# Moving the expert-input row store ahead of the layer-norm gain and bias, and applying gain and bias when the gathered rows are turned

A Trainium2 kernel in raw Bass, reviewed for correctness before it was run.

## The reference

~~~python
import jax, jax.numpy as jnp
from jax import lax
import numpy as np
D_MODEL = 1024
BATCH = 1
SEQ = 512
DEPTH = 1
N_MIXERS = 2
D_RNN = 1280
LRU_BLOCKS = 16
LRU_BLOCK_W = D_RNN // LRU_BLOCKS
CONV_W = 4
LRU_C = 8.0
N_HEADS = 16
N_KV_HEADS = 4
HEAD_DIM = 64
GROUP = N_HEADS // N_KV_HEADS
WINDOW = 128
ATT_BLOCK = WINDOW
Q_DIM = N_HEADS * HEAD_DIM
KV_DIM = N_KV_HEADS * HEAD_DIM
QKV_DIM = Q_DIM + 2 * KV_DIM
N_GROUPS = 4
EXPERTS_PER_GROUP = 8
N_EXPERTS = N_GROUPS * EXPERTS_PER_GROUP
TOP_K = 2
D_EXPERT = 512
MOE_BLOCK = 128
ALPHA = (2 * DEPTH) ** 0.25
BETA = (8 * DEPTH) ** -0.25
LN_EPS = 1e-5
N_REC_LAYERS = (DEPTH + N_MIXERS - 1) // N_MIXERS
N_ATT_LAYERS = DEPTH // N_MIXERS
def layer_norm(x, g, b):
    xf = x.astype(jnp.float32)
    mu = jnp.mean(xf, axis=-1, keepdims=True)
    xc = xf - mu
    var = jnp.mean(xc * xc, axis=-1, keepdims=True)
    y = xc * lax.rsqrt(var + LN_EPS) * g.astype(jnp.float32) + b.astype(jnp.float32)
    return y.astype(x.dtype)
def _linear_recurrence_combine(c1, c2):
    a1, b1 = c1
    a2, b2 = c2
    return a1 * a2, a2 * b1 + b2
def rglru_block(x, w_in, conv_w, conv_b, w_r, b_r, w_i, b_i, lam, w_out):
    B, S, _ = x.shape
    gate, xr = jnp.split(x @ w_in, 2, axis=-1)
    xp = jnp.pad(xr, ((0, 0), (CONV_W - 1, 0), (0, 0)))
    xc = conv_b + sum(xp[:, k:k + S] * conv_w[k] for k in range(CONV_W))
    xb = xc.reshape(B, S, LRU_BLOCKS, LRU_BLOCK_W)
    r = jax.nn.sigmoid(jnp.einsum('bsnk,nkj->bsnj', xb, w_r).reshape(B, S, D_RNN) + b_r)
    i = jax.nn.sigmoid(jnp.einsum('bsnk,nkj->bsnj', xb, w_i).reshape(B, S, D_RNN) + b_i)
    log_a = -LRU_C * r.astype(jnp.float32) * jax.nn.softplus(-lam.astype(jnp.float32))
    a = jnp.exp(log_a)
    u = jnp.sqrt(-jnp.expm1(2.0 * log_a)) * (i * xc).astype(jnp.float32)
    _, h = lax.associative_scan(_linear_recurrence_combine, (a, u), axis=1)
    y = h.astype(x.dtype) * jax.nn.gelu(gate)
    return y @ w_out
def alibi_slopes():
    return 2.0 ** (-8.0 * jnp.arange(1, N_HEADS + 1, dtype=jnp.float32) / N_HEADS)
def _with_prev_block(t):
    prev = jnp.concatenate([jnp.zeros_like(t[:, :1]), t[:, :-1]], axis=1)
    return jnp.concatenate([prev, t], axis=2)
def swa_sink_alibi(x, w_qkv, sinks, w_o):
    B, S, _ = x.shape
    NB = S // ATT_BLOCK
    qkv = x @ w_qkv
    q = qkv[..., :Q_DIM].reshape(B, NB, ATT_BLOCK, N_KV_HEADS, GROUP, HEAD_DIM) * (HEAD_DIM ** -0.5)
    k = qkv[..., Q_DIM:Q_DIM + KV_DIM].reshape(B, NB, ATT_BLOCK, N_KV_HEADS, HEAD_DIM)
    v = qkv[..., Q_DIM + KV_DIM:].reshape(B, NB, ATT_BLOCK, N_KV_HEADS, HEAD_DIM)
    kk = _with_prev_block(k)
    vv = _with_prev_block(v)
    s = jnp.einsum('bnqkgd,bnskd->bnkgqs', q, kk).astype(jnp.float32)
    qi = jnp.arange(ATT_BLOCK)[:, None]
    sj = jnp.arange(2 * ATT_BLOCK)[None, :]
    dist = qi - sj + ATT_BLOCK
    valid = (dist >= 0) & (dist < WINDOW)
    not_before_start = (jnp.arange(NB)[:, None, None] > 0) | (sj[None] >= ATT_BLOCK)
    mask = valid[None] & not_before_start
    slopes = alibi_slopes().reshape(N_KV_HEADS, GROUP)
    s = s - slopes[:, :, None, None] * dist.astype(jnp.float32)
    s = jnp.where(mask[None, :, None, None], s, -jnp.inf)
    sink = sinks.astype(jnp.float32).reshape(N_KV_HEADS, GROUP)[None, None, :, :, None, None]
    m = jnp.maximum(jnp.max(s, axis=-1, keepdims=True), sink)
    p = jnp.exp(s - m)
    denom = jnp.sum(p, axis=-1, keepdims=True) + jnp.exp(sink - m)
    o = jnp.einsum('bnkgqs,bnskd->bnqkgd', (p / denom).astype(x.dtype), vv)
    return o.reshape(B, S, Q_DIM) @ w_o
def hier_moe(x, w_rg, b_rg, w_re, b_re, w1, w3, w2):
    B, S, D = x.shape
    T = B * S
    TK = T * TOP_K
    xf = x.reshape(T, D)
    g_logits = (xf @ w_rg + b_rg).astype(jnp.float32)
    g_idx = jnp.argmax(g_logits, axis=-1)
    g_gate = jnp.take_along_axis(jax.nn.softmax(g_logits, axis=-1), g_idx[:, None], axis=1)
    e_logits = (xf @ w_re + b_re).astype(jnp.float32).reshape(T, N_GROUPS, EXPERTS_PER_GROUP)
    e_in_group = jnp.take_along_axis(e_logits, g_idx[:, None, None], axis=1)[:, 0]
    top_v, top_i = lax.top_k(e_in_group, TOP_K)
    gates = jax.nn.softmax(top_v, axis=-1) * g_gate
    expert = g_idx[:, None] * EXPERTS_PER_GROUP + top_i
    flat_e = expert.reshape(TK)
    order = jnp.argsort(flat_e)
    sorted_e = flat_e[order]
    counts = jnp.bincount(flat_e, length=N_EXPERTS)
    padded = ((counts + MOE_BLOCK - 1) // MOE_BLOCK) * MOE_BLOCK
    starts = jnp.cumsum(counts) - counts
    pends = jnp.cumsum(padded)
    pstarts = pends - padded
    dest = pstarts[sorted_e] + (jnp.arange(TK) - starts[sorted_e])
    slot_dest = jnp.zeros_like(dest).at[order].set(dest)
    n_blocks = -(-(TK + N_EXPERTS * (MOE_BLOCK - 1)) // MOE_BLOCK)
    n_rows = n_blocks * MOE_BLOCK
    xbuf = jnp.zeros((n_rows, D), x.dtype).at[slot_dest].set(jnp.repeat(xf, TOP_K, axis=0))
    block_start = jnp.arange(n_blocks) * MOE_BLOCK
    block_e = jnp.minimum(jnp.sum(block_start[:, None] >= pends[None, :], axis=1), N_EXPERTS - 1)
    def expert_block(args):
        xb, e = args
        hdn = jax.nn.silu(xb @ w1[e]) * (xb @ w3[e])
        return hdn @ w2[e]
    ybuf = lax.map(expert_block, (xbuf.reshape(n_blocks, MOE_BLOCK, D), block_e)).reshape(n_rows, D)
    y_slots = ybuf[slot_dest].reshape(T, TOP_K, D)
    out = jnp.einsum('tk,tkd->td', gates.astype(x.dtype), y_slots)
    return out.reshape(B, S, D)
def first_inputs(seed: int = 0) -> dict:
    key = jax.random.key(seed)
    ks = jax.random.split(key, 24)
    def nrm(k, shape, scale):
        return jax.random.normal(k, shape, jnp.float32) * scale
    x = nrm(ks[0], (BATCH, SEQ, D_MODEL), 1.0)
    rec_w_in = nrm(ks[1], (N_REC_LAYERS, D_MODEL, 2 * D_RNN), D_MODEL ** -0.5)
    rec_conv_w = nrm(ks[2], (N_REC_LAYERS, CONV_W, D_RNN), CONV_W ** -0.5)
    rec_conv_b = nrm(ks[3], (N_REC_LAYERS, D_RNN), 0.01)
    rec_w_r = nrm(ks[4], (N_REC_LAYERS, LRU_BLOCKS, LRU_BLOCK_W, LRU_BLOCK_W), LRU_BLOCK_W ** -0.5)
    rec_b_r = nrm(ks[5], (N_REC_LAYERS, D_RNN), 0.01)
    rec_w_i = nrm(ks[6], (N_REC_LAYERS, LRU_BLOCKS, LRU_BLOCK_W, LRU_BLOCK_W), LRU_BLOCK_W ** -0.5)
    rec_b_i = nrm(ks[7], (N_REC_LAYERS, D_RNN), 0.01)
    a_c = jax.random.uniform(ks[8], (N_REC_LAYERS, D_RNN), jnp.float32, minval=0.9, maxval=0.999)
    a0 = a_c ** (1.0 / LRU_C)
    rec_lambda = jnp.log(a0) - jnp.log1p(-a0)
    rec_w_out = nrm(ks[9], (N_REC_LAYERS, D_RNN, D_MODEL), BETA * D_RNN ** -0.5)
    col_scale = jnp.concatenate([jnp.ones((Q_DIM + KV_DIM,), jnp.float32), jnp.full((KV_DIM,), BETA, jnp.float32)])
    att_w_qkv = nrm(ks[10], (N_ATT_LAYERS, D_MODEL, QKV_DIM), D_MODEL ** -0.5) * col_scale
    att_sinks = nrm(ks[11], (N_ATT_LAYERS, N_HEADS), 0.5)
    att_w_o = nrm(ks[12], (N_ATT_LAYERS, Q_DIM, D_MODEL), BETA * Q_DIM ** -0.5)
    moe_w_group = nrm(ks[13], (DEPTH, D_MODEL, N_GROUPS), D_MODEL ** -0.5)
    moe_b_group = nrm(ks[14], (DEPTH, N_GROUPS), 0.01)
    moe_w_expert = nrm(ks[15], (DEPTH, D_MODEL, N_EXPERTS), D_MODEL ** -0.5)
    moe_b_expert = nrm(ks[16], (DEPTH, N_EXPERTS), 0.01)
    moe_w1 = nrm(ks[17], (DEPTH, N_EXPERTS, D_MODEL, D_EXPERT), D_MODEL ** -0.5)
    moe_w3 = nrm(ks[18], (DEPTH, N_EXPERTS, D_MODEL, D_EXPERT), D_MODEL ** -0.5)
    moe_w2 = nrm(ks[19], (DEPTH, N_EXPERTS, D_EXPERT, D_MODEL), BETA * D_EXPERT ** -0.5)
    ln_g = 1.0 + nrm(ks[20], (DEPTH, 2, D_MODEL), 0.02)
    ln_b = nrm(ks[21], (DEPTH, 2, D_MODEL), 0.02)
    return {'x': x, 'rec_w_in': rec_w_in, 'rec_conv_w': rec_conv_w, 'rec_conv_b': rec_conv_b,
            'rec_w_r': rec_w_r, 'rec_b_r': rec_b_r, 'rec_w_i': rec_w_i, 'rec_b_i': rec_b_i,
            'rec_lambda': rec_lambda, 'rec_w_out': rec_w_out, 'att_w_qkv': att_w_qkv,
            'att_sinks': att_sinks, 'att_w_o': att_w_o, 'moe_w_group': moe_w_group,
            'moe_b_group': moe_b_group, 'moe_w_expert': moe_w_expert, 'moe_b_expert': moe_b_expert,
            'moe_w1': moe_w1, 'moe_w3': moe_w3, 'moe_w2': moe_w2, 'ln_g': ln_g, 'ln_b': ln_b}
def first_block(x, rec_w_in, rec_conv_w, rec_conv_b, rec_w_r, rec_b_r, rec_w_i, rec_b_i, rec_lambda,
              rec_w_out, att_w_qkv, att_sinks, att_w_o, moe_w_group, moe_b_group, moe_w_expert,
              moe_b_expert, moe_w1, moe_w3, moe_w2, ln_g, ln_b):
    for layer in range(DEPTH):
        j = layer // N_MIXERS
        if layer % N_MIXERS == 0:
            h = rglru_block(x, rec_w_in[j], rec_conv_w[j], rec_conv_b[j], rec_w_r[j], rec_b_r[j],
                            rec_w_i[j], rec_b_i[j], rec_lambda[j], rec_w_out[j])
        else:
            h = swa_sink_alibi(x, att_w_qkv[j], att_sinks[j], att_w_o[j])
        x = layer_norm(ALPHA * x + h, ln_g[layer, 0], ln_b[layer, 0])
        f = hier_moe(x, moe_w_group[layer], moe_b_group[layer], moe_w_expert[layer], moe_b_expert[layer],
                     moe_w1[layer], moe_w3[layer], moe_w2[layer])
        x = layer_norm(ALPHA * x + f, ln_g[layer, 1], ln_b[layer, 1])
    return x
DEPTH_2 = 2
FOURIER_WIDTH = 512
FOURIER_GROUP = FOURIER_WIDTH // N_GROUPS
CONV_WIDTH = 512
CONV_K = 3
POOL_WIDTH = 512
POOL_GROUP = POOL_WIDTH // N_GROUPS
POOL_WINDOWS = (2, 4, 8, 16)
OUT_GROUP = D_MODEL // N_GROUPS
N_BRANCHES = 3
D_FF = 2816
EPS = 1e-6
OFF_F = 0
OFF_B = OFF_F + FOURIER_WIDTH
OFF_C = OFF_B + CONV_WIDTH
OFF_V = OFF_C + CONV_WIDTH
OFF_P = OFF_V + CONV_WIDTH
OFF_G = OFF_P + POOL_WIDTH
IN_WIDTH = OFF_G + N_BRANCHES * D_MODEL
def rmsnorm(x, g):
    xf = x.astype(jnp.float32)
    y = xf * lax.rsqrt(jnp.mean(xf * xf, axis=-1, keepdims=True) + EPS)
    return (y * g.astype(jnp.float32)).astype(x.dtype)
def swiglu(h, w1, w3, w2):
    return (jax.nn.silu(h @ w1) * (h @ w3)) @ w2
def fourier_mix(u, w_map):
    b, s, _ = u.shape
    ug = u.reshape(b, s, N_GROUPS, FOURIER_GROUP).astype(jnp.float32)
    f = jnp.fft.fftn(ug, axes=(1, 3), norm="ortho").real.astype(u.dtype)
    y = jnp.einsum("bsgc,gcd->bsgd", f, w_map)
    return y.reshape(b, s, D_MODEL)
def short_conv(bg, cg, v, w_conv, w_out):
    z = cg * v
    zp = jnp.pad(z, ((0, 0), (1, 1), (0, 0)))
    conv = w_conv[0] * zp[:, :-2] + w_conv[1] * zp[:, 1:-1] + w_conv[2] * zp[:, 2:]
    return (bg * conv) @ w_out
def pool_mix(u, w_map, scale):
    s = u.shape[1]
    t = jnp.arange(s, dtype=jnp.float32)
    outs = []
    for i, w in enumerate(POOL_WINDOWS):
        half = w // 2
        ug = u[..., i * POOL_GROUP:(i + 1) * POOL_GROUP].astype(jnp.float32)
        cs = jnp.pad(jnp.cumsum(ug, axis=1), ((0, 0), (1, 0), (0, 0)))
        padded = jnp.pad(cs, ((0, 0), (half, half), (0, 0)), mode="edge")
        win = padded[:, w:w + s] - padded[:, :s]
        count = jnp.minimum(t + half, float(s)) - jnp.maximum(t - half, 0.0)
        pooled = win / count[None, :, None] - ug
        outs.append(pooled.astype(u.dtype) @ w_map[i])
    return jnp.concatenate(outs, axis=-1) * scale
def second_inputs(seed: int = 0) -> dict:
    key = jax.random.key(seed)
    ks = jax.random.split(key, 20)
    f32 = jnp.float32
    def nrm(k, shape, fan_in):
        return jax.random.normal(k, shape, f32) * (fan_in ** -0.5)
    def gain(k, shape):
        return 1.0 + 0.02 * jax.random.normal(k, shape, f32)
    L, D = DEPTH_2, D_MODEL
    return {
        "x": jax.random.normal(ks[0], (BATCH, SEQ, D), f32),
        "g_ffn1": gain(ks[1], (L, D)),
        "w1_a": nrm(ks[2], (L, D, D_FF), D),
        "w3_a": nrm(ks[3], (L, D, D_FF), D),
        "w2_a": nrm(ks[4], (L, D_FF, D), D_FF),
        "g_mix": gain(ks[5], (L, D)),
        "w_in": nrm(ks[6], (L, D, IN_WIDTH), D),
        "w_fourier": nrm(ks[7], (L, N_GROUPS, FOURIER_GROUP, OUT_GROUP), FOURIER_GROUP),
        "w_conv": nrm(ks[8], (L, CONV_K, CONV_WIDTH), CONV_K),
        "w_conv_out": nrm(ks[9], (L, CONV_WIDTH, D), CONV_WIDTH),
        "w_pool": nrm(ks[10], (L, N_GROUPS, POOL_GROUP, OUT_GROUP), POOL_GROUP),
        "pool_scale": gain(ks[11], (L, D)),
        "w_o": nrm(ks[12], (L, D, D), D),
        "g_ffn2": gain(ks[13], (L, D)),
        "w1_b": nrm(ks[14], (L, D, D_FF), D),
        "w3_b": nrm(ks[15], (L, D, D_FF), D),
        "w2_b": nrm(ks[16], (L, D_FF, D), D_FF),
        "g_final": gain(ks[17], (D,)),
    }
def second_block(x, g_ffn1, w1_a, w3_a, w2_a, g_mix, w_in, w_fourier, w_conv, w_conv_out,
              w_pool, pool_scale, w_o, g_ffn2, w1_b, w3_b, w2_b, g_final):
    b, s, d = x.shape
    for l in range(DEPTH_2):
        h = rmsnorm(x, g_ffn1[l])
        x = x + 0.5 * swiglu(h, w1_a[l], w3_a[l], w2_a[l])
        h = rmsnorm(x, g_mix[l])
        p = h @ w_in[l]
        gates = jax.nn.sigmoid(p[..., OFF_G:].astype(jnp.float32)).astype(x.dtype)
        gates = gates.reshape(b, s, N_BRANCHES, d)
        y_f = fourier_mix(p[..., OFF_F:OFF_B], w_fourier[l])
        y_c = short_conv(p[..., OFF_B:OFF_C], p[..., OFF_C:OFF_V], p[..., OFF_V:OFF_P],
                         w_conv[l], w_conv_out[l])
        y_p = pool_mix(p[..., OFF_P:OFF_G], w_pool[l], pool_scale[l])
        merged = gates[:, :, 0] * y_f + gates[:, :, 1] * y_c + gates[:, :, 2] * y_p
        x = x + merged @ w_o[l]
        h = rmsnorm(x, g_ffn2[l])
        x = x + 0.5 * swiglu(h, w1_b[l], w3_b[l], w2_b[l])
    return rmsnorm(x, g_final)
def setup_inputs(seed=0):
    out = dict(first_inputs(seed))
    for name, value in second_inputs(seed + 1).items():
        if name != "x":
            out[name + "_2"] = value
    return out
def reference(
    x, rec_w_in, rec_conv_w, rec_conv_b, rec_w_r, rec_b_r, rec_w_i, rec_b_i, rec_lambda,
    rec_w_out, att_w_qkv, att_sinks, att_w_o, moe_w_group, moe_b_group, moe_w_expert,
    moe_b_expert, moe_w1, moe_w3, moe_w2, ln_g, ln_b, g_ffn1_2, w1_a_2, w3_a_2, w2_a_2, g_mix_2,
    w_in_2, w_fourier_2, w_conv_2, w_conv_out_2, w_pool_2, pool_scale_2, w_o_2, g_ffn2_2,
    w1_b_2, w3_b_2, w2_b_2, g_final_2,
):
    x = first_block(
        x, rec_w_in, rec_conv_w, rec_conv_b, rec_w_r, rec_b_r, rec_w_i, rec_b_i, rec_lambda,
        rec_w_out, att_w_qkv, att_sinks, att_w_o, moe_w_group, moe_b_group, moe_w_expert,
        moe_b_expert, moe_w1, moe_w3, moe_w2, ln_g, ln_b,
    )
    return second_block(
        x, g_ffn1_2, w1_a_2, w3_a_2, w2_a_2, g_mix_2, w_in_2, w_fourier_2, w_conv_2,
        w_conv_out_2, w_pool_2, pool_scale_2, w_o_2, g_ffn2_2, w1_b_2, w3_b_2, w2_b_2,
        g_final_2,
    )
_drawn_inputs = setup_inputs
def setup_inputs(seed=0):
    import zlib
    import numpy as np
    out = dict(_drawn_inputs(seed))
    spreads = {}
    factors = {'rec_b_r': 25.311,
     'rec_b_i': 22.874,
     'moe_b_group': 5.355,
     'moe_b_expert': 4.321,
     'g_ffn1_2': 4.136,
     'pool_scale_2': 22.042,
     'g_ffn2_2': 34.131,
     'g_final_2': 22.911,
     'g_mix_2': 3.591}
    for name, (base, spread) in spreads.items():
        noise = np.random.default_rng([zlib.crc32(name.encode()), seed]).standard_normal(out[name].shape)
        drawn = base * np.exp(spread * noise) if base else spread * noise
        out[name] = __import__('jax').numpy.asarray(drawn.astype(out[name].dtype))
    for name, factor in factors.items():
        out[name] = (out[name] * factor).astype(out[name].dtype)
    return out
~~~

## The kernel before

This version passed the check below.

Parts that the change does not touch are left out, as marked.

~~~python
from contextlib import ExitStack
import concourse.bass as bass
from concourse import mybir
F32 = mybir.dt.float32
F32R = mybir.dt.float32r
BF16 = mybir.dt.bfloat16
U32 = mybir.dt.uint32
ALU = mybir.AluOpType
ACT = mybir.ActivationFunctionType
AX_X = mybir.AxisListType.X
P = 128
T = 512
D = 1024
TT = T // P
DT = D // P
R = 1280
RT = R // P
LRU_BLOCKS = 16
LRU_W = R // LRU_BLOCKS
CONV_W = 4
NG = 4
EPG = 8
NE = NG * EPG
FE = 512
FET = FE // P
FF = 2816
FFT = FF // P
LAYERS = 2
ALPHA = 2.0 ** 0.25
LN_EPS = 1e-5
RMS_EPS = 1e-6
W = 1024
FIRST = P // 2
NPAIR = NE // 2
EXTRA = 2 * T // (FIRST + 1)
FULL = -(-(T - FIRST) // P)
NBLK = NPAIR + EXTRA
BIG = 1e30
IN_F, IN_B, IN_C, IN_V, IN_P, IN_G = 0, 4, 8, 12, 16, 20
QUARTER = P // 2
# ... lines 41 to 43 left out
BD_PARTS = [(i, j, h) for j in range(RT) for h in range(2) for i in gate_inputs(j, h)]
PARAM_GROUPS = [("conv_w", CONV_W * RT), ("conv_b", RT), ("b_r", RT), ("b_i", RT), ("lam", RT),
# ... lines 46 to 48 left out
PCOL = {}
NPAR = 0
# ... lines 51 to 53 left out
C_IDENT = 0
C_UPPER = C_IDENT + P
C_IOTA = C_UPPER + P
C_GRANK = C_IOTA + P
C_ERANK = C_GRANK + TT * NG
C_EPAIR = C_ERANK + TT * NE
C_EROW = C_EPAIR + TT * NE
C_SLOT = C_EROW + TT * NE
C_REST = C_SLOT + 2 * TT
C_ROW4 = C_REST + 2 * TT
C_EDGE = C_ROW4 + 1
NCONST = C_EDGE + 32
N_COS = T // 2 + 2
DFT_CHUNKS = [(0, [(0, T, 0), (1, N_COS, 0)]),
              (T + N_COS, [(2, N_COS, 0), (2, T // 2, T // 2), (3, T // 2, T // 2)])]
LOOK = 3
NRAW, NLATE, NSPLIT = 5, 1, 4
UNIT = 2 * W
NMORE, NOVER, NTOP, EARLY = 8, 4, 2, 5
NPAIRED = NRAW // 2
HALVES = 2
PER_PAIR = 2 * HALVES * 3
UNITS = PER_PAIR * NPAIR
RING = 7
BEHIND = 3
PAIR_F, PAIR_A, PAIR_M, PAIR_C, PAIR_P = 0, 4, 4, 12, 16
HALF = T // 2
KH = DT // 2
UP = FFT // 2
CHUNKS = UP // 2
TILES = [j + h * KH for j in range(KH) for h in range(2)]
N_REC = 3 * RT
BY_TOKEN = 3
SOFTPLUS_STEPS = 24
# ... lines 88 to 281 left out
SIGNALS = """acc ahi alo av b_act b_dve b_pe b_rows b_weight bd c11 c12 c21 c22 cba cbc cbm cbp cg cleared cm cntok cv cvr cvv
# ... lines 283 to 286 left out
def build(nc, io):
    with ExitStack() as ctx:
        def sb(name, shape, dt=F32, into=None):
            return (into or ctx).enter_context(nc.sbuf_tensor(name, shape, dt))
        s = {name: ctx.enter_context(nc.semaphore("s_" + name)) for name in SIGNALS}
        s_raw = [ctx.enter_context(nc.semaphore(f"s_raw{i}")) for i in range(NRAW + NMORE + NOVER + NTOP + NLATE)]
        s_xt = s_raw[NRAW:NRAW + 4]
        s_gather = [ctx.enter_context(nc.semaphore(f"s_gather{i}")) for i in range(2)]
        s_sum = [ctx.enter_context(nc.semaphore(f"s_sum{i}")) for i in range(4)]
        bank = [ctx.enter_context(nc.psum_tensor(f"bank{i}", [P, 512], F32)) for i in range(8)]
# ... lines 297 to 407 left out
        x1_dram = nc.dram_tensor("x1_rows", (T, D), F32, kind="Internal").ap()
# ... lines 409 to 412 left out
        iota = consts[:, C_IOTA:C_IOTA + P]
        def par(name, k=0):
            c = PCOL[name] + k
            return params[:, c:c + 1]
# ... lines 417 to 419 left out
        NCH = len(blocks)
# ... lines 421 to 474 left out
        GLO_FF = [2 * UP * i + 24 * ((i + 1) // 2) for i in range(2 * LAYERS)]
        MIX_ORDER = [("u", 0), ("u", 1), ("u", 2), ("u", 3), ("c", 0), ("c", 1), ("p", 0), ("c", 2), ("f", 0), ("f", 1),
                     ("f", 2), ("f", 3), ("p", 1), ("c", 3), ("p", 2), ("p", 3)] + [("m", j) for j in range(DT)]
        GLO_MIX = [{key: 2 * UP * (2 * l + 1) + 24 * l + n + 1 for n, key in enumerate(MIX_ORDER)} for l in range(LAYERS)]
        Z_ORDER = ["c0", "c1", "p0", "c2", "p1", "c3", "p2", "p3"]
        Z_FREE = {"c0": -2, "c1": -1, "p0": 0, "c2": 2, "p1": 1, "c3": 4, "p2": 3, "p3": 5}
        GAINS = []
# ... lines 482 to 485 left out
        FORMS = [p % 3 != 1 for p in range(6)]
# ... lines 487 to 489 left out
        XF = [(0, 1), (1, 3), (3, 5), (5, 7)]
# ... lines 491 to 529 left out
        def tensor_program(e):
# ... lines 531 to 593 left out
            def turn(tt):
                e.wait_ge(s["xn"], tt + 1)
                for half in range(2):
                    b = free_bank(("turn", tt, half))
                    transpose4(lambda n: x_tok[:, tt, (4 * half + n) * P:(4 * half + n + 1) * P], b).then_inc(s["turn"], 1)
            for k in range(RT - BY_TOKEN):
                for tt in range(TT):
                    out_terms(k, tt)
            e.wait_ge(s["par"], 32)
            for tt in range(TT):
                for k in range(RT - BY_TOKEN, RT):
# ... lines 605 to 656 left out
            def up(n):
                for m, name in enumerate(("moe1", "moe3")):
                    b = free_bank(("up", n, m))
                    for v in range(HALVES):
                        w = [unit(name, 2 * n + h, v) for h in range(2)]
                        if m == 0 and v == 0:
                            e.wait_ge(s["xea"], n + 1)
                            e.wait_ge(s["xev"], n + 1)
                        for kk in range(4):
                            k = 4 * v + kk
# ... lines 667 to 729 left out
            with e.If(more != 0):
                e.wait_ge(s["cba"], 2 * TT * NPAIR - TT)
                e.wait_ge(s["cbc"], TT)
                for x in range(EXTRA):
                    e.wait_ge(s["b_rows"], 16 * (x + 1))
                    if x >= 1:
                        e.wait_ge(s["b_act"], 6 * x)
                        e.wait_ge(s["b_dve"], 12 * x)
                    for half in range(2):
                        transpose4(lambda q: xe[:, 0, (4 * half + q) * P:(4 * half + q + 1) * P], bank[half]) \
                            .then_inc(s["b_pe"], 1)
                    e.wait_ge(s["b_act"], 6 * x + 2)
                    for m in range(2):
                        for q in range(4):
# ... lines 744 to 749 left out
                    e.wait_ge(s["b_dve"], 12 * x + 2)
                    transpose4(lambda q: hd[:, 0, q * P:(q + 1) * P], bank[4]).then_inc(s["b_pe"], 1)
                    e.wait_ge(s["b_act"], 6 * x + 4)
                    for q in range(FET):
                        e.wait_ge(s["b_weight"], 16 * (12 * x + 8 + q + 1))
# ... lines 755 to 758 left out
                    for i in range(2 * TT):
                        tt, half = combined(0)[i]
                        e.wait_ge(s["b_dve"], 12 * x + half + 3)
                        if half:
                            e.wait_ge(s["b_act"], 6 * x + 6)
                        to, o = hoh[:, 0, tt * P:(tt + 1) * P], slice(half * T, (half + 1) * T)
                        e.matmul(bank[i][:, :] if i < 5 else bank[12 - i][:, :], to, ye_lo[:, 0, o], start=True, stop=False)
# ... lines 766 to 1072 left out
        def scalar_program(e):
            made = [0]
            def high(c):
                while made[0] <= min(c, NCH - 1):
# ... lines 1077 to 1087 left out
                    if k >= NSPLIT:
                        e.wait_ge(*released(k - NSPLIT))
                    e.activation(split_of(k)[0], source_of(k), ACT.Copy).then_inc(s["hi"], 1)
                    made[0] += 1
            def weights(c):
                while made[0] <= min(c + LOOK, (N_REC if c < N_REC else NCH) - 1) and blocks[made[0]][0] != "S":
                    high(made[0])
            weights(-LOOK)
            e.dma_start(params[:, :], io["params"]).then_inc(s["par"], 16)
            e.dma_start(consts[:, :], io["consts"]).then_inc(s["par"], 16)
            for k in range(DT):
                if k % 2 == 0:
                    e.wait_ge(s_xt[k // 2], 16)
                e.activation(x_hi[:, k, :], hs[:, k, :], ACT.Copy).then_inc(s["xhi"], 1)
            c8, minus_c8 = lamw[:, 7, :], lamw[:, 0, :]
            def recur(j):
                r = j % 2
                e.wait_ge(s["ri"], 2 * j + 1)
                if j >= 2:
                    e.wait_ge(s["av"], j - 1)
                e.activation(rg[:, r, :], bank_of(("r", j))[:, :], ACT.Sigmoid, bias=par("b_r", j)).then_inc(s["sg"], 1)
                e.wait_ge(s["ri"], 2 * j + 2)
                if j >= 2:
                    e.wait_ge(s["hh"], j - 1)
                e.activation(ig[:, r, :], bank_of(("i", j))[:, :], ACT.Sigmoid, bias=par("b_i", j)).then_inc(s["sg"], 1)
                e.wait_ge(s["sg"], 2 * j + 1)
                if j == 0:
                    e.wait_ge(s["spp"], SOFTPLUS_STEPS)
                if j >= 2:
                    e.wait_ge(s["mvp"], j - 1)
                e.activation(th[:, r, :], rg[:, r, :], ACT.Tanh, scale=c8[:, j:j + 1]).then_inc(s["th"], 1)
                e.activation(av[:, r, :], rg[:, r, :], ACT.Exp, scale=minus_c8[:, j:j + 1]).then_inc(s["av"], 1)
            def recur_root(j):
                e.wait_ge(s["mvp"], j + 1)
                e.activation(mv[:, j % 2, :], mv[:, j % 2, :], ACT.Sqrt).then_inc(s["rt1"], 1)
            def split_y(j):
                e.wait_ge(s["yy"], j + 1)
                if j >= RT - DT:
                    e.wait_ge(s["used"], 2 * RT)
                e.activation(x_hi[:, (DT + j) % RT, :], hs[:, j, :], ACT.Copy).then_inc(s["yhi"], 1)
            for j in range(RT):
                weights(j)
# ... lines 1130 to 1132 left out
                if j >= 2:
                    e.wait_ge(s["cv"], CONV_W * (j - 1))
                e.activation(xrp[:, j % 2, CONV_W - 1:], bank_of(("in", j))[:, :], ACT.Copy).then_inc(s["xr"], 1)
                if j == 0:
                    e.dma_start(bd[:, :, :], io["bd"]).then_inc(s["bd"], 16)
                    e.dma_start(x_tok[:, :, :], io["x"]).then_inc(s["xin"], 16)
                    e.wait_ge(s["par"], 32)
                    e.activation(lamw[:, 0, :], params[:, PCOL["lam"]:PCOL["lam"] + RT], ACT.Abs).then_inc(s["spa"], 1)
                    e.wait_ge(s["spa"], 1)
                    e.activation(lamw[:, 1, :], lamw[:, 0, :], ACT.Exp, scale=-1.0).then_inc(s["spa"], 1)
                if j >= BEHIND:
                    recur(j - BEHIND)
# ... lines 1145 to 1161 left out
            e.wait_ge(s["used"], 2 * RT + 2)
            e.dma_start(wr[:, :, :], io["wr"]).then_inc(s["router"], 16)
            e.dma_start(br[:, :], io["br"]).then_inc(s["router"], 16)
            def deviation(tt):
                e.wait_ge(s["stt"], 4 * tt + 4)
                e.activation(st[:, tt, 15:16], st[:, tt, 14:15], ACT.Sqrt).then_inc(s["sd"], 1)
            def turned(tt, half):
                e.wait_ge(s["turn"], 2 * tt + half + 1)
                b = bank_of(("turn", tt, half))
                for n in range(4):
                    k = 4 * half + n
                    e.activation(x1T[:, k, tt * P:(tt + 1) * P], b[:, n * P:(n + 1) * P], ACT.Identity,
                                 scale=par("ln_g", k), bias=par("ln_b", k)).then_inc(s["x1t"], 1)
            deviation(0)
            deviation(1)
            turned(0, 0)
            turned(0, 1)
            deviation(2)
            turned(1, 0)
            deviation(3)
            turned(1, 1)
            turned(2, 0)
            turned(2, 1)
            turned(3, 0)
            for tt in range(TT):
                for half in range(2):
                    e.wait_ge(s["turn"], 2 * TT + 2 * tt + half + 1)
                    e.activation(x_tok[:, tt, half * T:(half + 1) * T], bank_of(("back", tt, half))[:, :], ACT.Copy) \
                        .then_inc(s["x1g"], 1)
                e.wait_ge(s["x1g"], 2 * tt + 2)
                e.dma_start(x1_dram[tt * P:(tt + 1) * P, :], x_tok[:, tt, :]).then_inc(s["x1d"], 16)
            e.wait_ge(s["gat"], 1)
            e.activation(rt[:, 4, :, 0:NG], rt[:, 3, :, 0:NG], ACT.Exp).then_inc(s["gex"], 1)
            e.wait_ge(s["gat"], 2)
            e.activation(sm[:, 8, :], sm[:, 7, :], ACT.Exp).then_inc(s["gex"], 1)
            def x_turn(n):
                e.wait_ge(s["xtn"], 2 * n + 1)
                if n >= 2:
                    e.wait_ge(*expert_done("moe3", 2 * n - 3, HALVES - 1))
                e.activation(xeT[:, n % 2, 0:T], bank_of(("xt", n, 0))[:, :], ACT.Copy).then_inc(s["xea"], 1)
            def up(n):
                e.wait_ge(*expert_done("moe1", 2 * n + 1, HALVES - 1))
                if n >= 2:
                    e.wait_ge(s["hd"], n - 1)
                e.activation(sil[:, n % 2, :], bank_of(("up", n, 0))[:, :], ACT.Silu).then_inc(s["sil"], 1)
                if n + 1 < NPAIR:
                    x_turn(n + 1)
            def h_turn(n):
                e.wait_ge(s["htn"], n + 1)
                if n >= 2:
                    e.wait_ge(*expert_done("moe2", 2 * n - 3, HALVES - 1))
                e.activation(hT[:, n % 2, :], bank_of(("ht", n))[:, :], ACT.Copy).then_inc(s["htc"], 1)
            def down(n):
                e.wait_ge(s["dnm"], n + 1)
                e.wait_ge(s["lgc"], 5)
                if n >= 1:
                    e.wait_ge(s["cbm"], 2 * TT * n)
                for half in range(2):
                    if half:
                        e.wait_ge(*expert_done("moe2", 2 * n + 1, HALVES - 1))
                    e.activation(ye_hi[:, 0, half * T:(half + 1) * T], bank_of(("dn", n, half))[:, :], ACT.Copy,
                                 scale=gtab[:, n:n + 1]).then_inc(s["yea"], 1)
            x_turn(0)
            for n in range(NPAIR + 1):
                if n < NPAIR:
                    up(n)
                if n >= 1:
# ... lines 1229 to 1232 left out
            more = e.value_load(cnt[0:1, 0:1], min_val=0, max_val=EXTRA)
            e.wait_ge(s["mu"], UNITS)
            high(at["AB", 0, 0, 0])
            e.wait_ge(s["xtn"], 2 * NPAIR)
            for q in range(TT):
                e.wait_ge(s["cbm"], 2 * TT * (NPAIR - 1) + TT + q + 1)
                e.activation(xe[:, q // 2, q % 2 * T:q % 2 * T + T], bank_of(("cb", NPAIR - 1, TT + q))[:, :], ACT.Copy) \
                    .then_inc(s["cbc"], 1)
            high(at["AB", 0, 0, 1])
            def deviation_of(tt):
                e.wait_ge(s["stt"], 4 * TT + 4 * tt + 4)
                e.activation(st[:, tt, 15:16], st[:, tt, 14:15], ACT.Sqrt).then_inc(s["sd"], 1)
            def normed(a):
                e.wait_ge(s["srec"], TT + 2 * a + 2)
                e.activation(x_n[:, a, :], x_tok[:, a, :], ACT.Identity, scale=st[:, a, 16:17], bias=st[:, a, 17:18]) \
                    .then_inc(s["xn2"], 1)
            deviation_of(0)
            deviation_of(1)
            normed(0)
            deviation_of(2)
            normed(1)
            normed(2)
            deviation_of(3)
            with e.If(more != 0):
                for x in range(EXTRA):
                    for half in range(2):
                        e.wait_ge(s["b_pe"], 23 * x + half + 1)
                        e.activation(xeT[:, 0, half * T:(half + 1) * T], bank[half][:, :], ACT.Copy).then_inc(s["b_act"], 1)
                    e.wait_ge(s["b_pe"], 23 * x + 6)
                    e.activation(sil[:, 0, :], bank[2][:, :], ACT.Silu).then_inc(s["b_act"], 1)
                    e.wait_ge(s["b_pe"], 23 * x + 11)
                    e.activation(hT[:, 0, :], bank[4][:, :], ACT.Copy).then_inc(s["b_act"], 1)
                    e.wait_ge(s["b_pe"], 23 * x + 15)
                    for half in range(2):
                        e.activation(ye_hi[:, 0, half * T:(half + 1) * T], bank[5 + half][:, :], ACT.Copy,
                                     scale=gtab[:, NPAIR + x:NPAIR + x + 1]).then_inc(s["b_act"], 1)
                for tt in range(TT):
                    e.wait_ge(s["b_dve"], 12 * EXTRA + 4 * tt + 4)
                    e.activation(st[:, tt, 15:16], st[:, tt, 14:15], ACT.Sqrt).then_inc(s["b_act"], 1)
                e.wait_ge(s["b_dve"], 12 * EXTRA + 6 * TT)
            def square(p, n):
                j = TILES[n]
                if n == 0:
                    e.activation(rsq[:, :], xT[:, j, :], ACT.Square).then_inc(s["sqr"], 1)
                else:
                    if n >= 3:
                        e.wait_ge(s["acc"], ACC0[p] + n - 2)
                    e.activation(sq[:, n % 2, :], xT[:, j, :], ACT.Square).then_inc(s["sqr"], 1)
                if p == 6 and n == 4:
                    e.activation(rcol[:, 0:1], ones[:, 0:1], ACT.Sqrt)
            def finish(p, n, name, count):
                j = TILES[n]
                e.wait_ge(s[name], count)
                if GAINS[p] is None:
                    square(p, n)
                    return
                if not FORMS[p]:
                    e.activation(xg_hi[:, j, :], xT[:, j, :], ACT.Copy, scale=par(*GAINS[p][j])).then_inc(s["xgh"], 1)
                    square(p, n)
                    return
                k, f = n // 2, XGF0[p] + 6 * (n // 2)
                t = ft[:, k % 2, :, :]
                if n % 2 == 0:
                    e.wait_ge(s["xgf"], f + 1)
                    e.activation(xf_hi[:, k, 0:HALF], t[:, 0, 0:HALF], ACT.Copy, scale=-1.0).then_inc(s["xgh"], 1)
                    square(p, n)
                    return
                e.wait_ge(s["xgf"], f + 3)
                e.activation(xf_hi[:, k, HALF:3 * HALF], t[:, 1, :], ACT.Copy).then_inc(s["xgh"], 1)
                e.wait_ge(s["xgf"], f + 5)
                e.activation(xf_hi[:, k, 3 * HALF:5 * HALF], t[:, 2, :], ACT.Copy).then_inc(s["xgh"], 1)
                e.wait_ge(s["xgf"], f + 6)
                e.activation(xf_hi[:, k, 5 * HALF:7 * HALF], t[:, 3, :], ACT.Copy).then_inc(s["xgh"], 1)
                square(p, n)
            def stream(n):
                if n < DT:
                    j = TILES[n]
                    e.wait_ge(s["fin"], n + 1)
                    e.activation(xT[:, j, :], bank_of(("fin", n))[:, :], ACT.Identity,
                                 scale=par("ln_g", DT + j), bias=par("ln_b", DT + j)).then_inc(s["fta"], 1)
            def first_high(k, form, of, width):
                t = ft[:, k % 2, :, :].rearrange("p a n -> p (a n)")
                e.wait_ge(s["xgf"], 6 * k + (1, 3, 5, 6)[of])
                e.activation(xf_hi[:, k, form * HALF:form * HALF + width], t[:, of * T:of * T + width], ACT.Copy,
                             scale=1.0 if of else -1.0).then_inc(s["xgh"], 1)
            stream(0)
            stream(1)
# ... lines 1320 to 1333 left out
            def split(g, src):
                e.activation(pair_of(g)[0], src, ACT.Copy).then_inc(s["ghi"], 1)
            def up_act(n):
                for h in range(2):
                    e.wait_ge(s["uu"], 2 * n + 1 + h)
                    e.activation(uu[:, n % UP % 2, h, :], uu[:, n % UP % 2, h, :], ACT.Silu).then_inc(s["sl"], 1)
            def up_split(n):
                j = n % UP
                for h in range(2):
                    e.wait_ge(s["mm"], 2 * n + 1 + h)
                    e.activation(g_hi[:, hidden(j) + 2 * h, :], vv[:, n % UP % 2, h, :], ACT.Copy).then_inc(s["ghi"], 1)
            def take(n, key, step, which):
                for m in range(2):
                    e.wait_ge(s["pr"], 14 * n + step + m)
                    if n >= 1:
                        e.wait_ge(s[("c11", "c12", "c22")[which]], 2 * n - 1 + m)
                    e.activation(snap[:, m, which, :], bank_of((key, n, m))[:, 0:HALF], ACT.Copy).then_inc(s["snap"], 1)
            def high_e(n):
                for m in range(2):
                    i, j = n // UP, n % UP
                    e.wait_ge(s["wsum"], 4 * n + 3 + m)
                    if n >= 1:
                        e.wait_ge(s["pr"], 14 * (n - 1) + 11 + m)
                    e.activation(e_hi[:, m, :], up_raw(i, j, m, 0)[:, T:W], ACT.Copy).then_inc(s["ehi"], 1)
            def swiglu(i):
                p = ff_pass(i)
# ... lines 1360 to 1392 left out
            def mixers(l):
# ... lines 1394 to 1403 left out
                def pool_branch(i):
# ... lines 1405 to 1408 left out
                    e.wait_ge(s["zf"], 8 * l + Z_FREE[f"p{i}"] + 1)
                    e.activation(z[:, half:half + T], tmp[:, i % 2, :], ACT.Copy).then_inc(s["pz"], 1)
                    e.wait_ge(s["pp"], 4 * l + i + 1)
                    split(PAIR_P + i, tmp[:, 2 + i % 2, :])
# ... lines 1413 to 1420 left out
                for r in range(8):
                    e.wait_ge(*((s["tsm"], 7 * l + r + 1) if r < 7 else released(at["dft_c", l])))
                    e.activation(pair_of(PAIR_A + r)[0], bank_of(("ts", l, r))[:, :], ACT.Copy).then_inc(s["ahi"], 1)
                conv_end(0)
                conv_branch(1)
# ... lines 1426 to 1431 left out
                for g in range(4):
# ... lines 1433 to 1436 left out
                    if g >= 2:
                        e.wait_ge(s["tmf"], 4 * l + g - 1)
                    e.activation(tmp[:, q, :], bank_of(("tm", l, g))[:, :], ACT.Copy).then_inc(s["tmc"], 1)
                    e.wait_ge(s["tmf"], 4 * l + g + 1)
                    split(PAIR_F + g, tmp[:, 2 + q, :])
# ... lines 1442 to 1470 left out
        def pool_program(e):
# ... lines 1472 to 1485 left out
            def softplus():
                L = [lamw[:, i, :] for i in range(8)]
# ... lines 1488 to 1507 left out
                    e.wait_ge(s["un"], j - 1)
                e.tensor_tensor(mv[:, r, :], av[:, r, :], av[:, r, :], ALU.mult).then_inc(s["sq"], 1)
                e.wait_ge(s["sg"], 2 * j + 2)
                e.wait_ge(s["cv"], CONV_W * (j + 1))
                e.tensor_tensor(ig[:, r, :], ig[:, r, :], xc[:, j, :], ALU.mult).then_inc(s["ix"], 1)
            for j in range(RT):
                weights(j)
                if j == 0:
                    softplus()
                if j >= BEHIND:
                    recur(j - BEHIND)
            for j in range(RT):
                weights(RT + j)
                if j < BEHIND:
                    recur(RT - BEHIND + j)
            for k in range(RT):
                weights(2 * RT + k)
            def gather(n):
                if n == 0:
                    e.wait_ge(s["idx"], 3)
                    e.wait_ge(s["rows"], 1)
                    e.wait_ge(s["x1d"], 16 * TT)
                if n >= 2:
                    e.wait_ge(s["xtn"], 2 * n - 2)
                e.indirect_dma_start(
                    xe[:, n % 2, :], None, x1_dram, bass.IndirectOffsetOnAxis(ap=gidx[:, n:n + 1], axis=0),
                    bounds_check=T - 1, oob_is_err=False).then_inc(s_gather[n % 2], 16)
            e.wait_ge(s["turn"], 4 * TT)
            e.memset(xe[:, :, :], 0.0).then_inc(s["rows"], 1)
            gather(0)
            gather(1)
            for tt in range(TT):
                e.tensor_scalar(x_tok[:, tt, :], x_tok[:, tt, :], ALPHA, 1.0, ALU.mult, ALU.mult).then_inc(s["rows"], 1)
            for n in range(2, NPAIR - 1):
                gather(n)
            e.wait_ge(s["cntok"], 1)
            more = e.value_load(cnt[0:1, 0:1], min_val=0, max_val=EXTRA)
            gather(NPAIR - 1)
            e.wait_ge(s["cba"], 2 * TT * (NPAIR - 1))
            for q in range(TT):
                x = x_tok[:, TT // 2 + q // 2, q % 2 * T:q % 2 * T + T]
                e.wait_ge(s["cbc"], q + 1)
                e.tensor_tensor(x, x, xe[:, q // 2, q % 2 * T:q % 2 * T + T], ALU.add).then_inc(s["cbp"], 1)
            def first_low(key):
                c = at[key]
                hi, lo = split_of(c)
                e.wait_ge(s["hi"], c + 1)
                e.tensor_tensor(lo, source_of(c), hi.bitcast(F32), ALU.subtract).then_inc(s["lo_pool"], 1)
            first_low(("AB", 0, 0, 0))
            first_low(("AB", 0, 0, 1))
            with e.If(more != 0):
                e.wait_ge(s["mu"], UNITS)
                e.wait_ge(s["cbp"], TT)
                e.memset(o_raw, 0.0).then_inc(s["rows"], 1)
                e.wait_ge(s["rows"], TT + 2)
                for x in range(EXTRA):
                    if x >= 1:
                        e.wait_ge(s["b_pe"], 23 * x - 21)
                    e.indirect_dma_start(
                        xe[:, 0, :], None, x1_dram, bass.IndirectOffsetOnAxis(ap=gidx[:, NPAIR + x:NPAIR + x + 1], axis=0),
                        bounds_check=T - 1, oob_is_err=False).then_inc(s["b_rows"], 16)
                    for n, (name, q) in enumerate([("moe1", q) for q in range(4)] + [("moe3", q) for q in range(4)]
# ... lines 1570 to 1652 left out
        def vector_program(e):
# ... lines 1654 to 1684 left out
            def conv(j):
                e.wait_ge(s["xr"], j + 1)
                if j == 0:
                    e.wait_ge(s["par"], 32)
                e.tensor_scalar(xc[:, j, :], xrp[:, j % 2, 0:T], par("conv_w", j), par("conv_b", j),
                                ALU.mult, ALU.add).then_inc(s["cv"], 1)
# ... lines 1691 to 1743 left out
            for tt in range(TT + 1):
# ... lines 1745 to 1755 left out
                if tt >= 1:
# ... lines 1757 to 1760 left out
                    e.tensor_scalar(x_tok[:, a, :], x_tok[:, a, :], st[:, a, 12:13], st[:, a, 16:17],
                                    ALU.subtract, ALU.mult).then_inc(s["xn"], 1)
            e.memset(ones_b[:, :], 1.0)
            e.tensor_copy(upper_b[:, :], upper)
# ... lines 1765 to 1770 left out
            e.wait_ge(s["router"], 32)
            e.tensor_scalar(lgT[:, :], bank[7][0:NG + NE, :], br[:, :], None, ALU.add).then_inc(s["lgc"], 1)
            e.wait_ge(s["lgm"], TT + 1)
            e.tensor_copy(lg[:, :, :], bank_of("lgt")[:, 0:TT * (NG + NE)].rearrange("p (a n) -> p a n", a=TT)) \
                .then_inc(s["lgc"], 1)
            e.wait_ge(s["lgc"], 2)
            S = lambda n: sm[:, n, :]
# ... lines 1778 to 1785 left out
            G = lambda n: rt[:, n, :, 0:NG]
# ... lines 1787 to 1819 left out
            C = lambda n: rt[:, 12, n, :]
            D_ = lambda n: rt[:, 13, n, :]
# ... lines 1822 to 1829 left out
            RANK, PAIR, START, BLOCK, ROW = (place[:, n, :] for n in range(5))
# ... lines 1831 to 1864 left out
                consts[:, C_REST:C_REST + 2 * TT].unsqueeze(2).to_broadcast([P, 2 * TT, NBLK]), ALU.mult).then_inc(s["idx"], 1)
            Tb = lambda n: tabs[:, n, :]
            e.wait_ge(s["tbm"], 1)
            e.tensor_scalar(Tb(0), bank_of("table")[:, 0:NBLK], 1.0, None, ALU.subtract).then_inc(s["lgc"], 1)
            e.wait_ge(s["lgc"], 4)
            step(e.tensor_scalar(Tb(1), Tb(0), 0.0, float(8 * T), ALU.is_lt, ALU.mult))
            step(e.tensor_tensor(Tb(2), Tb(0), Tb(1), ALU.add))
            e.tensor_copy(gidx[:, :], Tb(2)).then_inc(s["idx"], 1)
            e.wait_ge(s["gex"], 2)
            step(e.tensor_reduce(S(2), G(4), AX_X, ALU.add))
            step(e.reciprocal(S(3), S(2)))
            step(e.tensor_scalar(S(9), S(8), 1.0, None, ALU.add))
            step(e.reciprocal(S(10), S(9)))
            step(e.tensor_tensor(S(11), S(10), S(3), ALU.mult))
            e.tensor_tensor(S(12), S(11), S(8), ALU.mult).then_inc(s["gat"], 1)
            e.tensor_copy(cnt[:, :], C(3)[:, NE - 1:NE]).then_inc(s["cntok"], 1)
            earlier = rt[:, 5:9, :, :].rearrange("p k a n -> p (k a) n")[:, 0:EXTRA, :]
            step(e.tensor_tensor(earlier, C(3).unsqueeze(1).to_broadcast([P, EXTRA, NE]),
                                 iota[:, 0:EXTRA].unsqueeze(2).to_broadcast([P, EXTRA, NE]), ALU.is_le))
            step(e.tensor_reduce(wix[:, :, 0], earlier, AX_X, ALU.add))
            step(e.tensor_scalar(wix[:, :, 0], wix[:, :, 0], float(4 * P), consts[:, C_ROW4:C_ROW4 + 1], ALU.mult, ALU.add))
            step(e.tensor_tensor(widx[:, :, :], wix[:, :, :].to_broadcast([P, EXTRA, 4]),
                                 iota[:, 0:4].unsqueeze(1).to_broadcast([P, EXTRA, 4]), ALU.add))
            def x_turn(n):
                e.wait_ge(s["xtn"], 2 * n + 2)
                if n >= 2:
                    e.wait_ge(*expert_done("moe3", 2 * n - 3, HALVES - 1))
                e.tensor_copy(xeT[:, n % 2, T:D], bank_of(("xt", n, 1))[:, :]).then_inc(s["xev"], 1)
            def combine(n, i):
                tt, half = combined(n)[i]
                if n == 0 and i == 0:
                    e.wait_ge(s["rows"], TT + 1)
                elif i == 0:
                    e.wait_ge(s["cba"], 2 * TT * n)
                e.wait_ge(s["cbm"], 2 * TT * n + i + 1)
                x = x_tok[:, tt, half * T:(half + 1) * T]
                e.tensor_tensor(x, x, bank_of(("cb", n, i))[:, :], ALU.add).then_inc(s["cba"], 1)
            def slots(n, col):
                e.tensor_scalar(hoh[:, n % 2, :], tokens[:, :], Tb(2)[:, col:col + 1], None, ALU.is_equal).then_inc(s["hoh"], 1)
            def up(n):
                if n >= 2:
                    for i in range(2 * TT):
                        combine(n - 2, i)
                if n + 1 < NPAIR:
                    x_turn(n + 1)
                e.wait_ge(*expert_done("moe3", 2 * n + 1, HALVES - 1))
                e.wait_ge(s["sil"], n + 1)
                if n >= 2:
                    e.wait_ge(s["htn"], n - 1)
                e.tensor_tensor(hd[:, n % 2, :], sil[:, n % 2, :], bank_of(("up", n, 1))[:, :], ALU.mult) \
                    .then_inc(s["hd"], 1)
                slots(n, n)
            def gate_parts():
                gates = sm[:, 11:13, :].rearrange("p k a -> p (k a)")
                e.wait_ge(s["gat"], 3)
# ... lines 1920 to 1967 left out
            LAST = 2 * TT * (NPAIR - 1)
# ... lines 1969 to 1981 left out
            with e.If(more != 0):
                e.wait_ge(s["xn2"], TT - 1)
                e.wait_ge(s["xnv"], 1)
                for x in range(EXTRA):
                    e.wait_ge(s["b_pe"], 23 * x + 10)
                    e.wait_ge(s["b_act"], 6 * x + 3)
                    e.tensor_tensor(hd[:, 0, :], sil[:, 0, :], bank[3][:, :], ALU.mult).then_inc(s["b_dve"], 1)
                    e.tensor_scalar(hoh[:, 0, :], tokens[:, :], Tb(2)[:, NPAIR + x:NPAIR + x + 1], None, ALU.is_equal) \
                        .then_inc(s["b_dve"], 1)
                    for half in range(2):
                        o = slice(half * T, (half + 1) * T)
                        e.wait_ge(s["b_act"], 6 * x + half + 5)
                        e.scalar_tensor_tensor(ye_lo[:, 0, o], bank[5 + half][:, :], gtab[:, NPAIR + x:NPAIR + x + 1],
                                               ye_hi[:, 0, o].bitcast(F32), ALU.mult, ALU.subtract).then_inc(s["b_dve"], 1)
# ... lines 1996 to 2004 left out
                for tt in range(TT):
                    for h in range(2):
                        e.bn_stats(st[:, tt, h * 6:h * 6 + 6], x_tok[:, tt, h * T:(h + 1) * T]).then_inc(s["b_dve"], 1)
                    e.wait_ge(s["b_dve"], 12 * EXTRA + 4 * tt + 2)
                    e.bn_aggr(st[:, tt, 12:14], st[:, tt, 0:12]).then_inc(s["b_dve"], 1)
                    e.wait_ge(s["b_dve"], 12 * EXTRA + 4 * tt + 3)
                    e.tensor_scalar(st[:, tt, 14:15], st[:, tt, 13:14], LN_EPS, None, ALU.add).then_inc(s["b_dve"], 1)
                for tt in range(TT):
                    e.wait_ge(s["b_act"], 6 * EXTRA + tt + 1)
                    e.reciprocal(st[:, tt, 16:17], st[:, tt, 15:16]).then_inc(s["b_dve"], 1)
                    e.wait_ge(s["b_dve"], 12 * EXTRA + 4 * TT + 2 * tt + 1)
# ... lines 2016 to 2018 left out
            def finish(p, n, name, count):
# ... lines 2020 to 2025 left out
                if not FORMS[p]:
                    t = ft[:, n % 2, 0, :]
                    if n >= 2:
                        e.wait_ge(s["xgl"], XGL0[p] + n - 1)
                    e.tensor_scalar(t, xT[:, j, :], par(*GAINS[p][j]), None, ALU.mult).then_inc(s["xgf"], 1)
                    e.wait_ge(s["xgf"], XGF0[p] + n + 1)
                    e.wait_ge(s["xgh"], XGL0[p] + n + 1)
# ... lines 2033 to 2036 left out
                if k >= 2:
                    e.wait_ge(s["xgl"], h - 4)
                e.tensor_scalar(t[:, n % 2, :], xT[:, j, :], par(*GAINS[p][j]), None, ALU.mult).then_inc(s["xgf"], 1)
                b11, b12, b21, b22 = t[:, 0, 0:HALF], t[:, 0, HALF:T], t[:, 1, 0:HALF], t[:, 1, HALF:T]
                if n % 2 == 0:
# ... lines 2042 to 2062 left out
            def root(p):
                e.wait_ge(s["stm"], p + 1)
                e.tensor_scalar(rsq[:, :], bank[7][:, :], 1.0 / D, RMS_EPS, ALU.mult, ALU.add).then_inc(s["rs1"], 1)
                e.wait_ge(s["rs2"], p + 1)
                e.reciprocal(rsq[:, :], rsq[:, :]).then_inc(s["rs3"], 1)
# ... lines 2068 to 2205 left out
            def mixers(l):
                p = 3 * l + 1
                H = T // 2
# ... lines 2209 to 2333 left out
            e.wait_ge(s["stm"], 7)
            e.tensor_scalar(rcol[:, :], bank[7][:, 0:TT], 1.0 / D, RMS_EPS, ALU.mult, ALU.add).then_inc(s["rs1"], 1)
            e.wait_ge(s["rs2"], 7)
            e.reciprocal(rcol[:, :], rcol[:, :]).then_inc(s["rs3"], 1)
# ... lines 2338 to 2364 left out
def lay_out(inp):
# ... lines 2366 to 2423 left out
    c[:, C_GRANK:C_GRANK + TT * NG] = np.tile(NG - np.arange(NG), TT)
    c[:, C_ERANK:C_ERANK + TT * NE] = np.tile(NE - np.arange(NE), TT)
    c[:, C_EPAIR:C_EPAIR + TT * NE] = np.tile(np.arange(NE) // 2, TT)
    c[:, C_EROW:C_EROW + TT * NE] = np.tile(FIRST * (np.arange(NE) % 2), TT)
# ... lines 2428 to 2455 left out
def kernel(**inputs):
# ... lines 2457 to 2461 left out
    for name, a in lay_out(inputs).items():
        arrays[f"in_{name}"] = a
        args[name] = nc.dram_tensor(f"in_{name}", a.shape, mybir.dt.from_np(a.dtype), kind="ExternalInput").ap()
    args["out"] = nc.dram_tensor("out_0", (TT, P, D), F32, kind="ExternalOutput").ap()
# ... lines 2466 to 2470 left out
~~~

## The change

The rows that the expert gathers read are now stored to `x1_dram` as soon as they are normalised, instead of after the turn, the gain and bias, and the turn back. The Pool queue issues the four stores, one per token tile. ScalarE and VectorE then apply `ln_g` and `ln_b` while they move each gathered, transposed block out of PSUM into `xeT`. This takes the store off the ScalarE path before the first gather, so `gather(0)` and `gather(1)` need not wait for all the back-transposes to be copied.

~~~diff
--- before.py
+++ after.py
@@ -1185,21 +1185,23 @@
             turned(3, 0)
             for tt in range(TT):
                 for half in range(2):
                     e.wait_ge(s["turn"], 2 * TT + 2 * tt + half + 1)
+                    e.wait_ge(s["x1d"], 16 * (tt + 1))
                     e.activation(x_tok[:, tt, half * T:(half + 1) * T], bank_of(("back", tt, half))[:, :], ACT.Copy) \
                         .then_inc(s["x1g"], 1)
-                e.wait_ge(s["x1g"], 2 * tt + 2)
-                e.dma_start(x1_dram[tt * P:(tt + 1) * P, :], x_tok[:, tt, :]).then_inc(s["x1d"], 16)
             e.wait_ge(s["gat"], 1)
             e.activation(rt[:, 4, :, 0:NG], rt[:, 3, :, 0:NG], ACT.Exp).then_inc(s["gex"], 1)
             e.wait_ge(s["gat"], 2)
             e.activation(sm[:, 8, :], sm[:, 7, :], ACT.Exp).then_inc(s["gex"], 1)
             def x_turn(n):
                 e.wait_ge(s["xtn"], 2 * n + 1)
                 if n >= 2:
                     e.wait_ge(*expert_done("moe3", 2 * n - 3, HALVES - 1))
-                e.activation(xeT[:, n % 2, 0:T], bank_of(("xt", n, 0))[:, :], ACT.Copy).then_inc(s["xea"], 1)
+                for k in range(4):
+                    f = e.activation(xeT[:, n % 2, k * P:(k + 1) * P], bank_of(("xt", n, 0))[:, k * P:(k + 1) * P], ACT.Identity,
+                                     scale=par("ln_g", k), bias=par("ln_b", k))
+                f.then_inc(s["xea"], 1)
             def up(n):
                 e.wait_ge(*expert_done("moe1", 2 * n + 1, HALVES - 1))
                 if n >= 2:
                     e.wait_ge(s["hd"], n - 1)
@@ -1256,9 +1258,13 @@
             with e.If(more != 0):
                 for x in range(EXTRA):
                     for half in range(2):
                         e.wait_ge(s["b_pe"], 23 * x + half + 1)
-                        e.activation(xeT[:, 0, half * T:(half + 1) * T], bank[half][:, :], ACT.Copy).then_inc(s["b_act"], 1)
+                        for q in range(4):
+                            k = 4 * half + q
+                            f = e.activation(xeT[:, 0, k * P:(k + 1) * P], bank[half][:, q * P:(q + 1) * P], ACT.Identity,
+                                             scale=par("ln_g", k), bias=par("ln_b", k))
+                        f.then_inc(s["b_act"], 1)
                     e.wait_ge(s["b_pe"], 23 * x + 6)
                     e.activation(sil[:, 0, :], bank[2][:, :], ACT.Silu).then_inc(s["b_act"], 1)
                     e.wait_ge(s["b_pe"], 23 * x + 11)
                     e.activation(hT[:, 0, :], bank[4][:, :], ACT.Copy).then_inc(s["b_act"], 1)
@@ -1531,12 +1537,16 @@
                     e.wait_ge(s["xtn"], 2 * n - 2)
                 e.indirect_dma_start(
                     xe[:, n % 2, :], None, x1_dram, bass.IndirectOffsetOnAxis(ap=gidx[:, n:n + 1], axis=0),
                     bounds_check=T - 1, oob_is_err=False).then_inc(s_gather[n % 2], 16)
+            for tt in range(TT):
+                e.wait_ge(s["xn"], tt + 1)
+                e.dma_start(x1_dram[tt * P:(tt + 1) * P, :], x_tok[:, tt, :]).then_inc(s["x1d"], 16)
             e.wait_ge(s["turn"], 4 * TT)
             e.memset(xe[:, :, :], 0.0).then_inc(s["rows"], 1)
             gather(0)
             gather(1)
+            e.wait_ge(s["x1g"], 2 * TT)
             for tt in range(TT):
                 e.tensor_scalar(x_tok[:, tt, :], x_tok[:, tt, :], ALPHA, 1.0, ALU.mult, ALU.mult).then_inc(s["rows"], 1)
             for n in range(2, NPAIR - 1):
                 gather(n)
@@ -1888,9 +1898,12 @@
             def x_turn(n):
                 e.wait_ge(s["xtn"], 2 * n + 2)
                 if n >= 2:
                     e.wait_ge(*expert_done("moe3", 2 * n - 3, HALVES - 1))
-                e.tensor_copy(xeT[:, n % 2, T:D], bank_of(("xt", n, 1))[:, :]).then_inc(s["xev"], 1)
+                for q in range(4):
+                    f = e.tensor_scalar(xeT[:, n % 2, T + q * P:T + (q + 1) * P], bank_of(("xt", n, 1))[:, q * P:(q + 1) * P],
+                                        par("ln_g", 4 + q), par("ln_b", 4 + q), ALU.mult, ALU.add)
+                f.then_inc(s["xev"], 1)
             def combine(n, i):
                 tt, half = combined(n)[i]
                 if n == 0 and i == 0:
                     e.wait_ge(s["rows"], TT + 1)
~~~

## The check

The check is the build for the chip, then a run in the instruction-level simulator with its race detector on. The run must end, and the outputs must be finite and agree with the reference within bounds. The ways it can end:

A. it passes
B. a data race: two accesses to the same memory (SBUF, PSUM or DRAM) that nothing orders, a PSUM bank conflict among them
C. a semaphore race: a wait that different increments can meet, or an increment or clear that is not ordered with a wait and can change what the wait sees
D. deadlock or hang: instructions wait on each other for ever, whether the build finds the cycle, the simulator stops, or the run times out
E. NaN or inf turns up in an output or on the way
F. wrong values: finite, but they differ from the reference by more than the check allows
G. a read of memory that was never written or still holds another tile's data, or an access out of bounds
H. the build refuses the kernel: no space, an operand or instruction that the hardware rules do not allow, or a check of the builder such as low-precision accumulation
I. the chip stops the program with an error

## The review, before the run

**`x_tok`: Pool store against ScalarE overwrite (least trusted).** VectorE normalises each tile in place and raises `xn`. Pool waits `xn >= tt + 1` and starts a DMA that reads `x_tok[:, tt, :]`. ScalarE later overwrites the same bytes with the `back` result, guarded only by `e.wait_ge(s["x1d"], 16 * (tt + 1))`.

All four stores raise the one semaphore `x1d` by 16. Between them Pool waits only on `xn`, never on `x1d`. VectorE raises `xn` without regard to the stores, so all four can be in flight at once.

The ScalarE waits are for 16, 32, 48 and 64. Only 64 needs every increment. The Trainium skill's DMA page says that a transfer's 16 increments come from engines that finish independently. It adds that two in-flight DMAs sharing a semaphore can meet an intermediate threshold before the first has finished. For example, 12 increments from store 0 and 4 from store 1 satisfy the wait for 16 while store 0 still reads partitions that ScalarE is about to overwrite. A shared issuing queue does not repair this.

The `turn` wait does not help. A count of 9 proves that PE finished reading `x_tok` for the first turns, but says nothing about the DMA read.

Before the change `x1d` had one consumer in the code shown, `e.wait_ge(s["x1d"], 16 * TT)`, which needed the total. The old stores were ordered after ScalarE's writes by `x1g`. Elsewhere the kernel avoids the new pattern: `s_gather[n % 2]` for two gathers in flight, a separate `s_xt[k // 2]` per input load, and only the total 32 for `par` and `router`. The shared `b_weight` counter has intermediate waits, but that branch may not run and its issue code is not fully shown.

**DRAM rows.** `gather(0)` still waits for `x1d >= 64`, which needs all four stores. Later gathers follow on Pool. Safe.

**Pool scaling of `x_tok`.** The new `e.wait_ge(s["x1g"], 2 * TT)` requires all eight ScalarE copies. The store reads are covered by the 64 in `gather(0)`. Safe.

**Deadlock.** Pool issues the stores before `e.wait_ge(s["turn"], 4 * TT)`. The stores need only `xn`, which needs neither `x1d` nor the back copies. If a bank release waits for `x1g`, ScalarE can still advance because the stores are already queued. No cycle found.

**Increment counts.** Four activations or four `tensor_scalar` instructions replace one copy, and only the last increments. `xea` and `xev` still rise once per pair, and `b_act` once per half. The engines run in order, and the kernel already leaves earlier writes such as `ones_b` without an increment. Safe.

**Banks and `xeT`.** The `xt` banks are released after the fourth read. The four 128-column slices tile each half exactly. The `moe3` guard on reusing slot `n % 2` still precedes the first write.

**Layout and gain.** After the transpose, partitions are features within a 128-wide chunk and columns are rows. Chunk `4 * half + q` takes `par("ln_g", k)`, as `turned` does. VectorE uses `4 + q` for the upper half. Both engines have already waited `par >= 32`.

**Numerics.** Gain and bias are the same affine as before, and the routers still use `x1T`. Empty slots now become `ln_b` instead of zero; they stay finite, and the `hoh` match on token index still keeps them out of the combination. Scattered stale rows were already possible.

**Build rules.** PSUM input with `[P, 1]` scalars from SBUF is legal on both engines. `Identity` with pointer scale and bias is already used. The store is an ordinary SBUF-to-DRAM copy in one dtype.

The remaining doubt is whether the detector treats DMAs of one Pool queue as completing in order. If it does, the version passes. If it does not, the `x1d` wait is ambiguous, and the resulting conflict on `x_tok` might be named a data race instead.

Chances: A 32%, B 9%, C 50%, D 2%, E 1%, F 3%, G 1%, H 1%, I 1%.

Forecast: C

## The result

The version failed with a semaphore race.

~~~text
SemaphoreRace: Activation (I-1726) waits for semaphore $204 s_x1d >= 16, which can be met by Pool (I-12390) (incremented it to 16) and also by Pool (I-12396) (incremented it to 64): on hardware the wait may pass after either.
~~~

## The repair

A later version passed the same check. Against the failing version:

~~~diff
--- before.py
+++ after.py
@@ -1180,19 +1180,19 @@
             turned(1, 0)
             deviation(3)
             turned(1, 1)
             turned(2, 0)
             turned(2, 1)
             turned(3, 0)
             for tt in range(TT):
                 for half in range(2):
                     e.wait_ge(s["turn"], 2 * TT + 2 * tt + half + 1)
-                    e.wait_ge(s["x1d"], 16 * (tt + 1))
+                    e.wait_ge(s["x1d"], 16 * TT)
                     e.activation(x_tok[:, tt, half * T:(half + 1) * T], bank_of(("back", tt, half))[:, :], ACT.Copy) \
                         .then_inc(s["x1g"], 1)
             e.wait_ge(s["gat"], 1)
             e.activation(rt[:, 4, :, 0:NG], rt[:, 3, :, 0:NG], ACT.Exp).then_inc(s["gex"], 1)
             e.wait_ge(s["gat"], 2)
             e.activation(sm[:, 8, :], sm[:, 7, :], ACT.Exp).then_inc(s["gex"], 1)
             def x_turn(n):
                 e.wait_ge(s["xtn"], 2 * n + 1)
                 if n >= 2:
~~~

## Why

**The fault.** The change moved the four row stores to the Pool queue:

`e.wait_ge(s["xn"], tt + 1)`
`e.dma_start(x1_dram[tt * P:(tt + 1) * P, :], x_tok[:, tt, :]).then_inc(s["x1d"], 16)`

All four raise the same semaphore, to a total of 4 × 16 = 64. Pool never waits on `x1d` between them. `xn` comes from VectorE. It needs the square roots that ScalarE makes in `deviation`, but all four of those stand before ScalarE's first wait on `x1d`, so no such wait holds a later store back.

ScalarE then waits for part of that total before it overwrites the tile a store is reading: `e.wait_ge(s["x1d"], 16 * (tt + 1))`. The thresholds are 16, 32, 48 and 64.

**How the message arises.** The only wait for 16 is the one at `tt == 0`, issued once for each `half`; the message does not say which half I-1726 is. It names Pool I-12390, which brought the count to 16, and Pool I-12396, which brought it to 64. Each trip of the store loop is one wait and one DMA, so three trips later is six instructions later. That fits the first and the fourth store.

The fourth store does not depend on ScalarE having passed its wait. The count may therefore stand at 16 or at 64 when the wait passes, and the sixteen increments that meet it need not all belong to the first store. The shared Pool queue was not accepted as an order between the stores.

The waits for 32 and 48 have the same form, though the tool names only one wait. The wait for 64 at `tt == 3` is sound, because it needs every increment. So is `e.wait_ge(s["x1d"], 16 * TT)` before `gather(0)`.

The old code had no such fault. There the stores followed the overwrites, ordered by `x1g`, and the only wait on `x1d` in the code shown was for the total.

**The repair.** It is one line: the ScalarE wait becomes `e.wait_ge(s["x1d"], 16 * TT)`. A count of 64 can only be reached when all four stores have finished, the store of tile `tt` among them. The overwrite is then ordered after the read, so this is a cure and not merely a way to quiet the check.

The price is that tile 0 waits for the store of tile 3. No cycle results: the stores are issued before Pool's waits on `turn` and `x1g`, and they need only `xn`.

**What has nothing to do with it.** Nothing else differs between the failing and the passing version. The gain and bias in both `x_turn` functions, the same in the `more` branch and the `x1g` wait before the scaling all remained in the version that passed; the stores stayed on Pool and on one semaphore.

**Not settled.** The run does not show whether a store really was still reading `x_tok` when ScalarE wrote it. Four separate semaphores, one per store, would keep the per-tile overlap if the kernel had that many left to allocate; that is not run.

## On a chip

Yes, it could do harm: the Trainium skill's "DMA: Bandwidth & Descriptors" says the sixteen increments come from engines that finish independently, so two DMAs in flight on one semaphore can meet a threshold before the first has finished. By the code, a store still reading `x_tok` would then pick up data that already carries gain and bias, and `x_turn` would apply them a second time to those gathered rows. No chip run is shown, and a store needs only `xn` while the overwrite also comes after the turns, so how often this would happen is unknown.

## The review in hindsight

The review was right. The deciding step was to list what holds one store back from the next: "Between them Pool waits only on `xn`, never on `x1d`." It then set the thresholds 16, 32, 48 and 64 against a total of 64 and noted "Only 64 needs every increment." It also rejected the `turn` wait as a substitute, because that wait proves that PE has finished reading but says nothing about the DMA.

One weakness lies in the closing doubt, "whether the detector treats DMAs of one Pool queue as completing in order", which kept 32% on a pass. The review had already written "A shared issuing queue does not repair this." The kernel's own habit, which it also listed, of separate semaphores for loads in flight or a wait for the full total, pointed the same way, apart from the `b_weight` counter that it named as a possible exception. The result settles the doubt for this wait: the queue was not taken as an order.

## What to carry to other kernels

When several DMAs raise one semaphore, find what keeps the later ones from being issued before a wait on a part of the total has passed. If nothing does, and the issuing engine does not wait for the earlier transfers before it issues the later ones, then among waits on that semaphore only one for the full total proves that any given transfer is done; one alternative is to give each transfer in flight its own semaphore. Check this above all when a change turns a DMA from the last user of a buffer into one whose read must finish before the buffer is overwritten, because a counter once waited on only for its total may then gain waits for parts of it.
